# A change to a kernel

A Trainium2 kernel in raw Bass. Each change is traced through the code before it is run; then its result is given, and at the end why.

## The inputs

From the reference program:

~~~python
D_MODEL = 1024
BATCH = 1
SEQ = 256
DEPTH = 2
HEAD_DIM = 64
ATTN_HEADS = 8
ATTN_WIDTH = ATTN_HEADS * HEAD_DIM
GLA_HEADS = 4
GLA_DK = 64
GLA_DV = 128
GLA_K_WIDTH = GLA_HEADS * GLA_DK
GLA_V_WIDTH = GLA_HEADS * GLA_DV
GLA_GATE_RANK = 16
GLA_TAU = 16.0
GLA_CHUNK = 64
MIX_WIDTH = ATTN_WIDTH + GLA_V_WIDTH
IN_WIDTH = 3 * ATTN_WIDTH + 2 * GLA_K_WIDTH + 2 * GLA_V_WIDTH + GLA_GATE_RANK
D_FF = -(-8 * D_MODEL // (3 * 256)) * 256
ROPE_THETA = 500000.0
ROPE_DIM = HEAD_DIM // 4
DILATED_PATTERNS = ((128, 1), (512, 4), (2048, 16))
N_PATTERNS = len(DILATED_PATTERNS)
N_KEYS = DILATED_PATTERNS[0][0] // DILATED_PATTERNS[0][1] + 1
Q_BLOCK = 128
RMS_EPS = 1e-6
F32 = jnp.float32
DEPTH_2 = 1
N_HEADS_FOX = 8
N_HEADS_MOBA = 8
FOX_WIDTH = N_HEADS_FOX * HEAD_DIM
MOBA_WIDTH = N_HEADS_MOBA * HEAD_DIM
MIX_WIDTH_2 = FOX_WIDTH + MOBA_WIDTH
IN_WIDTH_2 = 3 * FOX_WIDTH + 3 * MOBA_WIDTH + N_HEADS_FOX
MOBA_BLOCK = 256
MOBA_TOPK = 3
MOBA_Q_CHUNK = 64
TOP_K = 4
def setup_inputs(seed=0):
    out = dict(first_inputs(seed))
    for name, value in second_inputs(seed + 1).items():
        if name != "x":
            out[name + "_2"] = value
    return out
def setup_inputs(seed=0):
    import zlib
    import numpy as np
    out = dict(_drawn_inputs(seed))
    spreads = {}
    factors = {'b_ada_2': 4.525,
     'g_pre_mix_2': 6.004,
     'g_post_mix_2': 5.861,
     'b_forget_2': 8.0,
     'rel_bias_2': 3.91,
     'g_pre_ffn_2': 2.726,
     'g_post_ffn_2': 8.0,
     'b_router_2': 6.478,
     'b_gate_up_2': 8.0,
     'b_down_2': 52.876}
    for name, (base, spread) in spreads.items():
        noise = np.random.default_rng([zlib.crc32(name.encode()), seed]).standard_normal(out[name].shape)
        drawn = base * np.exp(spread * noise) if base else spread * noise
        out[name] = jnp.asarray(drawn.astype(out[name].dtype))
    for name, factor in factors.items():
        out[name] = (out[name] * factor).astype(out[name].dtype)
    return out
~~~

## The kernel

This version passes the check below. Parts that the changes do not touch are left out, as marked.

~~~python
import math
from contextlib import ExitStack
import concourse.bass as bass
import numpy as np
from concourse import mybir
P = 128
S = 256
T = S // P
D = 1024
KD = D // P
L = 2
HD = 64
AH = 8
# ... lines 14 to 19 left out
FB = F // P
NE, TOPK = 32, 4
SLOTS = 64
PARTS = S // SLOTS
FIRST = 0, NE - 1
MIXED = -(-(NE + len(FIRST) * (PARTS - 1)) // 2)
SAME = S * TOPK // (SLOTS + 1)
# ... lines 27 to 30 left out
LISTED = 2 * (MIXED + SAME + 2)
UP_ROWS, DOWN_ROWS = 2, 4
# ... lines 33 to 42 left out
BANK = 512
SLOT = 4096
DENSE_SLOTS = 3
RING = 6
IN_CHUNKS, OUT_CHUNKS = 6, 2
GU_CHUNKS = FB // 2
DN_BLOCKS = 3
# ... lines 50 to 75 left out
def constants():
# ... lines 77 to 95 left out
    for t in range(T):
        to = slice(0, P) if t == 0 else slice(P, 3 * P)
# ... lines 98 to 133 left out
PER = dict(
    x_ready=2 * T, sq_post=2 * T, sq_pre=2 * T, rstd_post=2 * T, rstd_pre=2 * T, pre_ready=2 * T,
    sq_attn=1, sq_gla=1, rstd_attn=1, rstd_gla=1, mixed_ready=2, transposed_a=3, transposed_b=3,
    ht_act=6, ht_dve=6, gains_ready=1, post_gains=32, gate_weights=32,
# ... lines 138 to 150 left out
PERG = dict(
    sel_ready=1, selected=1, gathered=2, xt_act=1, xt_dve=1, wt_t=1, wt_ready=1, gu_ready=2, gu_drained=2,
# ... lines 153 to 164 left out
EXPERT_SLOT, SPARE_SLOT = (0, 1, 3, 4, 2, 5), (RING, RING + 1)
EXPERT_SLOTS = RING + len(SPARE_SLOT)
FIRST_UP, FIRST_DOWN = ((3, 4, 2, 5), (0, 1, 3, 4)), ((SPARE_SLOT[0], 2), (SPARE_SLOT[1], 5))
# ... lines 168 to 190 left out
EXPERT_PLAN = expert_slots()
# ... lines 192 to 201 left out
def program(nc, A, const, out):
    ctx = ExitStack()
    with ctx:
# ... lines 205 to 213 left out
        XN = sb("XN", [P, T, D])
# ... lines 215 to 237 left out
        PA, PB, PC, PD = (pb(n) for n in ("PA", "PB", "PC", "PD"))
        def k_(name, rows=P):
            a, b = CONST[name]
            return K[0:rows, a:b]
        ident = k_("ident")
# ... lines 243 to 261 left out
        INC_LAYER = [half_rows(ring_r[:, 5, 2 * D:3 * D]), ACTC[:, 4 * D // S:5 * D // S, :]]
        INC_BLOCK = [ACTC[:, 2 * D // S:3 * D // S, :], ACTC[:, 4 * D // S:5 * D // S, :]]
# ... lines 264 to 291 left out
        ROWS = XN[:, :, :].rearrange("p t (c r i) -> p t c r i", r=UP_ROWS, i=P)
        ht = lambda a, n: HT[:, :, :].rearrange("p c s -> p (c s)")[:, a:a + n]
        XT = ht(0, 1024).rearrange("p (c n) -> p c n", c=KD)
# ... lines 295 to 304 left out
        EXPERT_OF = ar(5 * S, LISTED)
        XL, GATED, SIG, ACTV = (gl(4 * D + BANK * n, BANK) for n in range(4))
        BD = prob[0:NE, 0:3, :].rearrange("p a n -> p (a n)")[:, 0:D]
        PARTED = ar(768, 2 * S).rearrange("p (u s) -> p u s", u=2)
        SLOT_OF, GATE_OF = (gl(6144 + T * LISTED * n, T * LISTED).rearrange("p (t n) -> p t n", t=T) for n in (0, 1))
        RK = gl(6432, T * P).rearrange("p (t n) -> p t n", t=T)
        GATE = gl(6688, T * P).rearrange("p (t n) -> p t n", t=T)
        PERM = gl(6944, LISTED)
# ... lines 313 to 316 left out
        LISTS = 4 + LISTED
# ... lines 318 to 328 left out
        S_ = {}
# ... lines 330 to 336 left out
        (rel_ready, small_loaded, dist_done, dist_copied, dist_stored, flipped_loaded, flipped_done, bias_b_ready,
# ... lines 338 to 340 left out
         items_ready, gated_rows, bias_coarse, bias_chosen, row_act, row_dve) = (sem(n) for n in (
# ... lines 342 to 353 left out
        def upto(name, l, k):
            return S_[name], l * PER[name] + k
        def pair_(name, G, k):
            return S_[name], G * PERG[name] + k
        def pair_counts(eng):
            eng.wait_ge(items_ready, 1)
            return (eng.value_load(items[0:1, LISTED:LISTED + 1], min_val=1, max_val=2),
                    eng.value_load(items[0:1, LISTED + 1:LISTED + 2], min_val=1, max_val=SAME - 1),
                    eng.value_load(items[0:1, LISTED + 2:LISTED + 3], min_val=1, max_val=2),
                    eng.value_load(items[0:1, LISTED + 3:LISTED + 4], min_val=1, max_val=MORE))
# ... lines 364 to 366 left out
        def split(l, k):
            width = SLOT
            if l is L or k < OUT:
                i, to = (IN_SPLIT_2 if l is L else IN_SPLIT)[k], DENSE_SLOTS + k % 2
            elif k == OUT:
                i, to = IN_CHUNKS + OUT_CHUNKS - 1, DENSE_SLOTS + 1
            else:
                n = k - GU
                i, to = IN_CHUNKS + OUT_CHUNKS + n, DENSE_SLOTS + n % 2
# ... lines 376 to 393 left out
        def layer_chunk(l, i):
            w = lambda name: A[name][bass.ds(l, 1), :, :].rearrange("l (c p) n -> p (l c) n", p=P)
            if i < IN_CHUNKS + OUT_CHUNKS:
                name, n = ("w_in", IN_ORDER[i]) if i < IN_CHUNKS else ("w_out", i - IN_CHUNKS)
                src, rows, width = w(name)[:, :, n * BANK:(n + 1) * BANK], KD, BANK
# ... lines 399 to 402 left out
            else:
                n = DN_BLOCKS * (i - IN_CHUNKS - OUT_CHUNKS - GU_CHUNKS)
                rows, width = min(DN_BLOCKS, FB - n), D
# ... lines 406 to 411 left out
        def _(sp):
# ... lines 413 to 428 left out
            for i in range(IN_CHUNKS + OUT_CHUNKS):
# ... lines 430 to 436 left out
                for h in range(2):
                    rows = slice(h * KD // 2, (h + 1) * KD // 2)
# ... lines 439 to 449 left out
            def expert(G, x):
# ... lines 451 to 467 left out
            last, late, early, later = pair_counts(sp)
            def load_mixed(G, start, plan, behind):
                slots = [s for s, _ in EXPERT_PLAN[plan]]
# ... lines 471 to 479 left out
            def load_one(G, start, plan, behind):
                slots = [s for s, _ in EXPERT_PLAN[plan]]
# ... lines 482 to 506 left out
        def _(pool):
# ... lines 508 to 527 left out
            with pool.Fori(0, L) as l:
# ... lines 529 to 548 left out
                pool.dma_start(POSTG[:, 0, :], row("mix_post_norm").broadcast_to((P, D))).then_inc(S_["post_gains"], 16)
                pool.dma_start(POSTG[:, 1, :], row("ffn_post_norm").broadcast_to((P, D))).then_inc(S_["post_gains"], 16)
# ... lines 551 to 566 left out
            for n in range(2):
                pool.dma_start(ADAROWS[:, n * D:(n + 1) * D], A["b_ada_2"][0:1, (3 * n + 2) * D:(3 * n + 3) * D]
                               .broadcast_to((P, D))).then_inc(ada_rows_loaded, 16)
            pool.dma_start(POSTG[:, 0, :], A["g_post_mix_2"].broadcast_to((P, D))).then_inc(gates_loaded, 16)
            pool.dma_start(POSTG[:, 1, :], A["g_post_ffn_2"].broadcast_to((P, D))).then_inc(gates_loaded, 16)
# ... lines 572 to 579 left out
            for part in range(PARTS):
                rows = A["b_gate_up_2"][0].rearrange("e (u h n) -> h e u n", u=2, h=2)[part % 2]
# ... lines 582 to 588 left out
        def _(act):
# ... lines 590 to 607 left out
            def fill_rows(l, t):
                act.wait_ge(*upto(("transposed_a", "transposed_b")[t], l, 3))
                for c in range(KD // 2):
                    rows, src = slice(t * P, (t + 1) * P), (PA, PB)[t][:, 0, c * P:(c + 1) * P]
# ... lines 612 to 617 left out
                last.then_inc(S_["ht_act"], 1)
            def fill_ht(l, n, halves=range(2)):
                for half in halves:
# ... lines 621 to 633 left out
                    last.then_inc(S_["ht_act"], 1)
            def coarse(l, k):
                i, w, _, to = split(l, k)
# ... lines 637 to 645 left out
                A_(to, w, ACT.Copy).then_inc(S_["w_coarse"], 1)
            def rows_coarse(l, n, parts):
                for half, to in enumerate(parts):
                    if half == 0:
                        act.wait_ge(*upto("ht_act", l, 2 * n + 2))
                        act.wait_ge(*upto("ht_dve", l, 2 * n + 2))
                    rows = KD // len(parts)
# ... lines 653 to 676 left out
            act.dma_start(brow[:, 0:NE], A["b_router_2"].broadcast_to((P, NE))).then_inc(small_loaded, 16)
            act.dma_start(brow[:, NE:NE + AH], A["b_forget_2"].broadcast_to((P, AH))).then_inc(small_loaded, 16)
            with act.Fori(0, L) as l:
# ... lines 680 to 683 left out
                A_(QRAW.rearrange("p b s -> p (b s)"), banks(PC), ACT.Copy).then_inc(S_["q_raw"], 1)
# ... lines 685 to 691 left out
                A_(KRAW.rearrange("p b s -> p (b s)"), banks(PA), ACT.Copy).then_inc(S_["k_raw"], 1)
                act.wait_ge(*upto("gv_proj", l, 1))
                A_(GV[:, 0, :], PC[:, 0, :], ACT.Copy).then_inc(S_["gv_ready"], 1)
# ... lines 695 to 706 left out
                A_(GKT.rearrange("p a s -> p (a s)"), PB[:, 1, :], ACT.Copy).then_inc(S_["gqk_ready"], 1)
                for h in range(AH):
# ... lines 709 to 715 left out
                    A_(prob[:, 2 + h % 2, :], PA[:, 0, 0:3 * P], ACT.Copy).then_inc(S_["probs_ready"], 1)
                    if h == 0:
                        act.wait_ge(*upto("gv_proj", l, 2))
                        A_(GV[:, 1, :], PA[:, 1, :], ACT.Copy).then_inc(S_["gv_ready"], 1)
                    if h == 3:
                        act.wait_ge(*upto("gr_proj", l, 1))
                        A_(GRS[:, 0, :], PA[:, 1, :], ACT.Copy).then_inc(S_["gr_ready"], 1)
# ... lines 723 to 755 left out
                A_(modc[:, bass.ds(l, 1), :], PC[:, 0:1, 0:2 * KD], ACT.Copy).then_inc(S_["ada_cols"], 1)
# ... lines 757 to 760 left out
            def take(pair, done, n, q, k, val):
                if q is not None:
                    act.wait_ge(*upto("q_proj", L, n))
                    A_(q.rearrange("p b s -> p (b s)"), banks(pair), ACT.Copy, scale=-SCALE).then_inc(S_["q_ready"], 1)
                elif k is not None:
                    act.wait_ge(*upto("k_proj", L, n))
                    A_(k.rearrange("p b s -> p (b s)"), banks(pair), ACT.Copy).then_inc(S_["k_ready"], 1)
                else:
                    act.wait_ge(*upto("v_proj", L, n))
                    for t in range(T):
                        last = A_(val[t], pair[:, t, :], ACT.Copy)
                    last.then_inc(S_["v_ready"], 1)
            def take_flipped(n):
                act.wait_ge(flipped_done, n + 1)
                act.wait_ge(gates_biased, 1)
                A_(BIAS_B.rearrange("p h n -> p (h n)")[:, n * D:(n + 1) * D], banks(PD), ACT.Copy).then_inc(bias_b_ready, 1)
# ... lines 777 to 784 left out
            A_(DIST, PD[0:AH, 0, :], ACT.Copy).then_inc(dist_copied, 1)
# ... lines 786 to 796 left out
            def take_half(b):
                act.wait_ge(*upto("k_proj", L, 2 + b))
                A_(KB[:, 2 * b:2 * b + 2, :].rearrange("p b s -> p (b s)"), PA[:, b, :], ACT.Copy).then_inc(S_["k_ready"], 1)
# ... lines 800 to 805 left out
            for h in range(2 * AH):
# ... lines 807 to 811 left out
                A_(prob[:, 2 + h % 2, :], PA[:, h % 2, 0:3 * P], ACT.Copy).then_inc(S_["probs_ready"], 1)
# ... lines 813 to 815 left out
            for t in range(T):
                act.wait_ge(*upto(("transposed_a", "transposed_b")[t], L, 4))
                A_(ROWS[:, t], banks((PC, PD)[t]).rearrange("p (c i r) -> p c r i", i=P, r=UP_ROWS), ACT.Copy)                     .then_inc(S_["ht_act"], 1)
            act.wait_ge(top_ready, 1)
            for t in range(T):
                A_(PROBS(t), TOP(t)[:, 0:TOPK], ACT.Exp, bias=TSUM(t, 0), accum_out=TSUM(t, 1))
            for t in range(T):
                last = A_(WEIGHT(t), LOG(t), ACT.Exp, bias=TSUM(t, 0))
            last.then_inc(top_exp, 1)
            act.wait_ge(*upto("ht_act", L, 4 + 2 * T))
# ... lines 826 to 837 stand in the diff
            last, late, early, later = pair_counts(act)
            pairs = early * 2 + later * 2 + late + last + (LEAD + 1)
            with act.Fori(0, pairs) as G:
                act.wait_ge(*pair_("wt_t", G, 1))
                A_(WT, PB[:, 1, 0:S], ACT.Copy).then_inc(S_["wt_ready"], 1)
                for x in range(2):
                    act.wait_ge(*pair_("gu_ready", G, x + 1))
                    if x:
                        act.wait_ge(*pair_("actv_ready", G, 1))
                    A_(SIG, (PA, PB)[x][:, 0, :], ACT.Sigmoid, scale=ALPHA).then_inc(S_["sig_ready"], 1)
                    if x:
                        take_rows(G + 1)
                    act.wait_ge(*pair_("act_t", G, x + 1))
                    A_(ATT[x], (PA, PB)[x][:, 0, :].rearrange("p (j h n) -> p j h n", j=4, n=SLOTS), ACT.Copy) \
                        .then_inc(S_["att_ready"], 1)
                act.wait_ge(*pair_("dn_half", G, 1))
                A_(YP[:, 0:BANK], PA[:, 0, :], ACT.Copy).then_inc(S_["yp_act"], 1)
            norms(L, 1, [pair_("combined", pairs, t + 1) for t in range(T)], POST_FFN, None)
        @block.vector
        def _(dve):
            v = nc.vector
            steps = [0]
            def then(l, ins):
                ins.then_inc(S_["dve_step"], 1)
                steps[0] += 1
                dve.wait_ge(*upto("dve_step", l, steps[0]))
# ... lines 864 to 866 left out
            def fill_rows(l, t):
                dve.wait_ge(*upto(("transposed_a", "transposed_b")[t], l, 3))
                for c in range(KD // 2, KD):
                    rows, src = slice(t * P, (t + 1) * P), (PA, PB)[t][:, 1, (c - KD // 2) * P:(c - KD // 2 + 1) * P]
                    if l is not L:
                        last = v.tensor_scalar(HTC[:, c, rows], src, GC[:, 2 * KD + c:2 * KD + c + 1], None, ALU.mult)
                    else:
                        last = v.tensor_scalar(HT[:, c, rows], src, cols[:, 2, c:c + 1], cols[:, 3, c:c + 1], ALU.mult, ALU.add)
# ... lines 875 to 877 left out
            def fill_fine(l, t):
                dve.wait_ge(*upto("ht_dve", l, 4 + t + 1))
                dve.wait_ge(*upto("ht_act", l, 4 + t + 1))
                for c in range(KD):
                    at = slice((c % 4) * P, (c % 4 + 1) * P)
# ... lines 883 to 886 left out
            def residual(l, n, post, pre):
                for t in range(T):
                    if t == 0 and l is not L:
                        dve.wait_ge(*upto("post_gains", l, 32))
                    dve.wait_ge(*upto("sq_post", l, T * n + t + 1))
                    then(l, v.tensor_tensor(XN[:, t, :], banks((PC, PD)[t]), POSTG[:, n, :], ALU.mult))
                    behind = t and n == 0
                    if behind and l is not L:
# ... lines 895 to 898 left out
                    if behind and l is L:
# ... lines 900 to 902 left out
                    if pre is not None:
                        normed(l, n + 1, pre, t)
            def fill_ht(l, n, halves=range(2)):
                for half in halves:
                    dve.wait_ge(*upto(("transposed_a", "transposed_b")[half], l, n + 1))
                    if half == 0 and l is not L:
                        dve.wait_ge(*upto("gains_ready", l, 1))
                    for b in range(2):
                        c, src = 4 * half + 2 + b, (PA, PB)[half][:, 1, b * S:(b + 1) * S]
                        if l is not L:
# ... lines 913 to 920 left out
            def rows_fine(l, n, rest, parts):
                dve.wait_ge(*upto("ht_coarse", l, n + 1))
                for half, rounding in enumerate(parts):
                    rows = slice(half * KD // len(parts), (half + 1) * KD // len(parts))
                    last = v.tensor_tensor(rest[:, rows, :], HT[:, rows, :], rounding, ALU.subtract)
# ... lines 926 to 930 left out
            def modulation(l, some):
                for s in some:
# ... lines 933 to 937 left out
                    else:
                        dve.wait_ge(*upto("ada_used", l, s))
                        ins = v.scalar_tensor_tensor(acc, w, cc[:, kc:kc + 1], acc, ALU.mult, ALU.add)
# ... lines 941 to 946 left out
            def rope(l, raw, rot, cos, sin, tmp, add, ready):
                dve.wait_ge(const_loaded, 16)
                dve.wait_ge(*upto(ready[0] + "_raw", l, 1))
                v.tensor_tensor(tmp, raw, times(k_(cos), 1, 4), ALU.mult).then_inc(S_["dve_step"], 1)
# ... lines 951 to 1015 left out
            with dve.Fori(0, L) as l:
# ... lines 1017 to 1068 left out
                then(l, last)
# ... lines 1070 to 1110 left out
            then(L, last)
# ... lines 1112 to 1130 left out
            v.tensor_tensor(LF[:, 0], PB[:, 0, 0:T * AH].rearrange("p (t h) -> p t h", t=T),
                            times(brow[:, NE:NE + AH], 1, T), ALU.add).then_inc(forget_in, 1)
            dve.wait_ge(forget_step, 3)
            then(L, v.tensor_scalar(LF[:, 0], LF[:, 0], 0.0, None, ALU.min))
# ... lines 1135 to 1140 left out
            for h in range(AH):
# ... lines 1142 to 1145 left out
                for t in range(T):
                    part = slice(0, P) if t == 0 else slice(P, 3 * P)
                    last = v.scalar_tensor_tensor(BIAS_F[:, h, part], row[:, 0:(t + 1) * P], LF[:, 2, t, h:h + 1],
                                                  k_("causal")[:, part], ALU.subtract, ALU.add)
# ... lines 1150 to 1154 left out
                if h == AH + 3:
                    dve.wait_ge(*upto("attended", L, AH))
                    reciprocals(L, 0)
                elif h in (AH + 5, AH + 7):
                    last = attended(0, PC, 0, ((h - AH - 5) // 2,))
            last.then_inc(S_["mixed_ready"], 1)
            dve.wait_ge(*upto("attended", L, 2 * AH))
            reciprocals(L, T * AH)
            attended(T * AH, PB, AW).then_inc(S_["mixed_ready"], 1)
# ... lines 1164 to 1174 stand in the diff
                last.then_inc(S_["sel_ready"], 1)
            for t in range(T):
                v.memset(PADDED(t)[:, NE:], LOWEST)
            dve.wait_ge(router_counts, 1)
            for t in range(T):
                last = v.tensor_tensor(LOG(t), PA[:, 0, t * NE:(t + 1) * NE], brow[:, 0:NE], ALU.add)
            then(L, last)
            for t in range(T):
                last = v.max(TOP(t), LOG(t))
            then(L, last)
            for t in range(T):
                last = v.memset(TOP(t)[:, TOPK:8], LOWEST)
            then(L, last)
            for t in range(T):
                last = v.match_replace(LEFT(t), TOP(t), PADDED(t), TAKEN)
            then(L, last)
            for t in range(T):
                last = v.tensor_tensor(MASK(t).rearrange("p (r e) -> p r e", e=NE), times(LEFT(t)[:, 0:NE], 1, PARTS),
# ... lines 1193 to 1195 left out
                last = v.tensor_scalar(TSUM(t, 0), TOP(t)[:, 0:1], -1.0, None, ALU.mult)
            last.then_inc(top_ready, 1)
            def flags():
                dve.wait_ge(mask_ready, 1)
                dve.wait_ge(router_counts, 2)
                count = PA[:, 0, 2 * NE:2 * NE + 1]
                then(L, v.tensor_tensor(OTHER[:, 0:1], count, k_("upto_full"), ALU.is_le))
                v.scalar_tensor_tensor(FLAGS[:, 0:1], count, k_("over"), OTHER[:, 0:1], ALU.is_gt, ALU.mult)
                v.tensor_tensor(FLAGS[:, 1:2], count, k_("over_full"), ALU.is_gt).then_inc(flags_ready, 1)
# ... lines 1205 to 1210 stand in the diff
                last.then_inc(routed, 1)
            flags()
            dve.wait_ge(top_exp, 1)
            for t in range(T):
                last = v.reciprocal(TSUM(t, 2), TSUM(t, 1))
            then(L, last)
            for t in range(T):
# ... lines 1218 to 1223 stand in the diff
            then(L, v.scalar_tensor_tensor(PLACES[:, 0:1], PB[:, 0, 0:1], k_("moved"), k_("place"), ALU.mult, ALU.add))
            more, total = OTHER[:, 8:8 + MORE], OTHER[:, 1:2]
            v.tensor_tensor(PLACES[:, 1:2], PLACES[:, 1:2], k_("odd"), ALU.add)
            v.tensor_scalar(more, k_("iota")[:, LEAD + 1:LEAD + 1 + MORE], 4.0, PLACES[:, 2:3], ALU.mult, ALU.is_lt)
            v.tensor_scalar(total, PLACES[:, 3:4], -2.0, 2.0, ALU.add, ALU.max)
            then(L, v.tensor_scalar(OTHER[:, 0:1], PLACES[:, 0:1], 2.0 * LEAD, 2.0, ALU.is_ge, ALU.mult))
            v.tensor_scalar(OTHER[:, 2:3], more[:, 1:2], 4.0, 2.0 * LEAD + 4, ALU.mult, ALU.add)
            v.tensor_scalar(OTHER[:, 3:4], more[:, 1:2], 4.0, 4.0, ALU.mult, ALU.add)
            v.tensor_reduce(OTHER[:, 7:8], more, X_AXIS, ALU.add)
            then(L, v.tensor_tensor(OTHER[:, 6:7], PLACES[:, 0:1], OTHER[:, 0:1], ALU.add))
            v.tensor_scalar(OTHER[:, 4:5], PLACES[:, 0:1], OTHER[:, 2:3], total, ALU.is_ge, ALU.mult)
            then(L, v.tensor_scalar(OTHER[:, 5:6], PLACES[:, 1:2], 2.0 * LEAD + 2, OTHER[:, 3:4], ALU.is_ge, ALU.mult))
# ... lines 1236 to 1239 left out
            then(L, v.tensor_tensor(PLACES[:, 1:2], PLACES[:, 1:2], OTHER[:, 5:6], ALU.add))
            v.tensor_scalar(PERM, k_("iota"), PLACES[:, 0:1], FLAGS[:, 0:1], ALU.is_equal, ALU.mult)
            then(L, v.tensor_scalar(OTHER, k_("iota"), PLACES[:, 1:2], FLAGS[:, 1:2], ALU.is_equal, ALU.mult))
            v.tensor_tensor(PERM, PERM, OTHER, ALU.add).then_inc(perm_ready, 1)
            v.tensor_tensor(TURNS, NPAIRS[:, 2:3], NPAIRS[:, 3:4], ALU.add)
            then(L, v.tensor_scalar(PAIRF[:, LEAD:MIXED], k_("pairs")[:, LEAD:MIXED], PLACES[:, 2:3], None, ALU.is_lt))
            then(L, v.tensor_reduce(UNTURNED, PAIRF[:, LEAD:MIXED], X_AXIS, ALU.add))
            then(L, v.scalar_tensor_tensor(NPAIRS[:, 0:1], TURNS, -2.0, UNTURNED, ALU.mult, ALU.add))
            v.tensor_copy(items[:, LISTED:LISTED + 4], NPAIRS)
            dve.wait_ge(items_done, 1)
# ... lines 1250 to 1267 stand in the diff
            select_biases(0)
            def items_pair(G, used):
                for x in range(2):
                    dve.wait_ge(*pair_("gu_ready", G, x + 1))
                    v.tensor_scalar(XL, (PA, PB)[x][:, 1, :], 1 - LIMIT, 1 + LIMIT, ALU.max, ALU.min).then_inc(S_["gu_drained"], 1)
                    dve.wait_ge(*pair_("gu_drained", G, x + 1))
                    dve.wait_ge(*pair_("sig_ready", G, x + 1))
                    v.scalar_tensor_tensor(GATED, (PA, PB)[x][:, 0, :], LIMIT, XL, ALU.min, ALU.mult).then_inc(S_["gated"], 1)
                    dve.wait_ge(*pair_("gated", G, x + 1))
                    if x:
                        dve.wait_ge(*pair_("act_t", G, 1))
                    v.scalar_tensor_tensor(ACTV, SIG, SIG_LIMIT, GATED, ALU.min, ALU.mult).then_inc(S_["actv_ready"], 1)
                    dve.wait_ge(*pair_("actv_ready", G, x + 1))
# ... lines 1281 to 1287 stand in the diff
            with dve.Fori(0, LEAD) as m:
                items_pair(m, m * CHUNKS_MIXED + CHUNKS_MIXED)
            items_pair(LEAD, LEAD_CHUNKS)
            with dve.Fori(0, early * 2) as k:
                items_pair(k + (LEAD + 1), k * CHUNKS_MIXED + (LEAD_CHUNKS + CHUNKS_MIXED))
            with dve.Fori(0, late) as h:
                items_pair(early * 2 + h + (LEAD + 1), early * 24 + h * CHUNKS_SAME + (LEAD_CHUNKS + CHUNKS_SAME))
            with dve.Fori(0, later * 2 + last) as k:
                items_pair(early * 2 + late + k + (LEAD + 1),
                           early * 24 + late * CHUNKS_SAME + k * CHUNKS_MIXED + (LEAD_CHUNKS + CHUNKS_MIXED))
            residual(L, 1, POST_FFN, None)
        @block.tensor
        def _(pe):
            mm = nc.tensor.matmul
            def keep_busy(bank, n):
                for _ in range(n):
                    mm(bank[:, 0:S], ident, K[:, 0:S], start=True, stop=True)
# ... lines 1305 to 1315 left out
            def transpose(t, c):
                pair, b = (PA, c) if c < KD // 2 else (PB, c - KD // 2)
                return nc.tensor.transpose(pair[:, b // 2, (b % 2) * S + t * P:(b % 2) * S + (t + 1) * P],
                                           XN[:, t, c * P:(c + 1) * P], ident)
            def transpose_mixed(l, half):
                if half == 0 and l is not L:
# ... lines 1322 to 1327 left out
            def transpose_rows(l, t):
                pe.wait_ge(*upto("pre_ready", l, T + t + 1))
                for c in range(KD):
                    last = nc.tensor.transpose((PA, PB)[t][:, c // 4, (c % 4) * P:(c % 4 + 1) * P],
                                               XN[:, t, c * P:(c + 1) * P], ident)
                last.then_inc(S_[("transposed_a", "transposed_b")[t]], 1)
            def ht_ready(l, n, c):
                if c % 4 == 0:
                    pe.wait_ge(*upto("ht_act", l, 2 * n + c // 4 + 1))
                    pe.wait_ge(*upto("ht_dve", l, 2 * n + c // 4 + 1))
            def project_t(l, i, pair, done, blocks=range(4)):
                w = weights(l, i)
                w = w.rearrange("p (c n) -> p c n", n=BANK)
                for b in blocks:
# ... lines 1342 to 1347 left out
            def project_t_split(l, k, pair, done, blocks=range(4)):
# ... lines 1349 to 1352 left out
                for b in blocks:
                    acc, dims = pair[:, b // 2, (b % 2) * S:(b % 2 + 1) * S], slice(b * P, (b + 1) * P)
                    for c in range(KD):
                        whole = (INC_BLOCK if l is L else INC_LAYER)[2 * c // KD][:, c % (KD // 2), :]
# ... lines 1357 to 1360 left out
            def project_split(l, k, pair, done, tiles=range(T), between=None):
                pe.wait_ge(*upto("w_fine", l, k + 1))
                if k == 0 and l is not L:
                    pe.wait_ge(*upto("ht_fine", l, 1))
                for t in tiles:
                    if t and between is not None:
# ... lines 1367 to 1370 left out
            def split_product(l, k, acc, t, c):
                wf, wc = (w.rearrange("p (c n) -> p c n", n=BANK) for w in split(l, k)[2:])
                rows, whole = slice(t * P, (t + 1) * P), (INC_BLOCK if l is L else INC_LAYER)[2 * c // KD]
                mm(acc, whole[:, c % (KD // 2), rows], wc[:, c, :], start=c == 0, stop=False)
                mm(acc, whole[:, c % (KD // 2), rows], wf[:, c, :], start=False, stop=False)
                return mm(acc, INF[:, c, rows], wc[:, c, :], start=False, stop=c == KD - 1)
            def project_dealt(l, first, n):
                for u in range(first, first + n):
# ... lines 1379 to 1388 left out
            def project_out(l):
# ... lines 1390 to 1409 left out
                for t in range(T):
                    acc, rows = (PC, PD)[t][:, 1, :], slice(t * P, (t + 1) * P)
# ... lines 1412 to 1450 left out
            def attend(l, h, val=None, pair=PC):
                pe.wait_ge(*upto("probs_ready", l, h + 1))
                pt = prob[:, 2 + h % 2, :]
                to = slice(h % AH * HD, (h % AH + 1) * HD)
# ... lines 1455 to 1457 left out
                mm(pair[:, 1, to], pt[:, 2 * P:3 * P], val[1], start=False, stop=True).then_inc(S_["attended"], 1)
            def level(l, n):
# ... lines 1460 to 1464 left out
                for a in range(GH // 2):
                    for t in range(T):
                        for r in range(2):
                            dims, cols, to = slice(r * HD, (r + 1) * HD), slice(t * P, (t + 1) * P), (2 * t + a) * P
# ... lines 1469 to 1478 left out
            nc.tensor.transpose(PD[:, 0, 0:NROWS], GROWS, ident[0:NROWS, 0:NROWS]).then_inc(gains_t, 1)
            pe.wait_ge(filled, 2)
            with pe.Fori(0, L) as l:
# ... lines 1482 to 1535 left out
                for i in range(GU_CHUNKS):
# ... lines 1537 to 1540 left out
                    for t in range(T):
                        acc = gate_up_bank(i)[:, t, :].rearrange("p (u n) -> p u n", u=2)
                        rows = slice(t * P, (t + 1) * P)
                        if i == 0:
                            pe.wait_ge(*upto("ht_act", l, 4 + t + 1))
# ... lines 1546 to 1559 left out
                for tiles, blocks in (*((t, range(DN_BLOCKS)) for t in one), (both, range(DN_BLOCKS, tail)),
# ... lines 1561 to 1563 left out
                    for f in blocks:
# ... lines 1565 to 1576 left out
                        for t in tiles:
                            rows = slice(t * P, (t + 1) * P)
                            for n in range(2):
                                acc, at = (PC, PD)[t][:, n, :], slice(n * BANK, (n + 1) * BANK)
                                mm(acc, ACTC[:, f, rows], wc[:, at], start=f == 0, stop=False)
                                mm(acc, ACTC[:, f, rows], wf[:, at], start=False, stop=False)
                                last = mm(acc, ACTF[:, f, rows], wc[:, at], start=False, stop=f == FB - 1)
# ... lines 1584 to 1589 left out
                keep_busy(PB[:, 1, :], 7)
# ... lines 1591 to 1593 left out
            def flip(n):
# ... lines 1595 to 1599 left out
                for b in range(2):
                    at = (2 * n + b) * BANK
                    last = mm(PD[:, b, :], k_("flip"), FLIPPED.rearrange("p h n -> p (h n)")[:, at:at + BANK], start=True,
# ... lines 1603 to 1612 left out
            mm(PD[0:AH, 0, :], REL[:, :], k_("bucket", BUCKETS + 1), start=True, stop=True).then_inc(dist_done, 1)
            project_t_split(L, 0, PA, "k_proj")
            pe.wait_ge(log_forget, 1)
            upto_, lf = k_("upto"), LF[:, 0]
# ... lines 1617 to 1629 left out
            for h in range(AH):
                row = (PD, PB)[h // 4][:, h % 4 // 2, (h % 2) * S:(h % 2 + 1) * S]
                w = [lf[:, t, h:h + 1].broadcast_to((P, P)) for t in range(T)]
# ... lines 1633 to 1655 left out
            for t in range(T):
                keep_busy(PB[:, 1, :], (0, 3)[t])
                transpose_rows(L, t)
                keep_busy((PB, PA)[t][:, 1, :], (9, 1)[t])
                for c in (c + h for c in range(KD // 2) for h in (0, KD // 2)):
                    if t == 0:
                        pe.wait_ge(*upto("ht_act", L, 4 + t + 1))
# ... lines 1663 to 1665 left out
                    else:
                        pe.wait_ge(*upto(("ht_act", "ht_dve")[c // (KD // 2)], L, 4 + t + 1))
                    last = mm(PA[:, 0, t * NE:(t + 1) * NE], HT[:, c, t * P:(t + 1) * P], WR[:, c, :], start=c == 0,
# ... lines 1669 to 1671 left out
            for t in range(T):
                for c in range(KD):
                    last = nc.tensor.transpose(banks((PC, PD)[t])[:, c * P:(c + 1) * P], HT[:, c, t * P:(t + 1) * P], ident)
                last.then_inc(S_[("transposed_a", "transposed_b")[t]], 1)
            keep_busy(PA[:, 1, :], 3)
            pe.wait_ge(mask_ready, 1)
            mm(PA[:, 0, 0:NE], k_("before"), MASK(0)[:, 0:NE], start=True, stop=True)
            mm(PA[:, 0, NE:2 * NE], ones[:, :], MASK(0)[:, 0:NE], start=True, stop=False)
            mm(PA[:, 0, NE:2 * NE], k_("before"), MASK(1)[:, 0:NE], start=False, stop=True)
            for t in range(T):
                last = mm(PA[:, 0, 2 * NE:2 * NE + 1], MASK(t), ones[:, 0:1], start=t == 0, stop=t == T - 1)
            last.then_inc(router_counts, 1)
            pe.wait_ge(flags_ready, 1)
# ... lines 1685 to 1714 stand in the diff
                    for u in range(2):
                        for h in range(2):
                            at = (c % 2) * 2 * D + (2 * u + h) * BANK
                            last = mm((PA, PB)[x][h * SLOTS:(h + 1) * SLOTS, u, :], XT[:, c, x * SLOTS:(x + 1) * SLOTS],
                                      expert_slot[slot][:, at:at + BANK], start=c == 0, stop=c == KD - 1)
                return last
            def gate_up_bias(G, x):
                pe.wait_ge(bias_chosen, G * 2 + x + 1)
                for u in range(2):
                    last = mm((PA, PB)[x][:, u, :], BIAS_OF[x], BIAS[:, u * BANK:(u + 1) * BANK], start=False,
                              stop=True, skip_group_check=True)
                last.then_inc(S_["gu_ready"], 1)
            def transpose_gated(G, x):
                pe.wait_ge(*pair_("actv_ready", G, x + 1))
                for j in range(DOWN_ROWS):
                    last = nc.tensor.transpose((PA, PB)[x][:, 0, j * P:(j + 1) * P],
                                               ACTV.rearrange("a (p r) -> a r p", r=DOWN_ROWS)[:, j, :], ident)
                last.then_inc(S_["act_t"], 1)
            def transpose_weights(G):
                pe.wait_ge(*pair_("xt_dve", G, 1))
# ... lines 1735 to 1748 stand in the diff
                    gate_up_bias(G, x)
            def one_expert(G, slots, loaded):
                transpose_weights(G)
                for k in range(4):
                    for x in range(2):
                        if k == 0 and x == 1:
                            pe.wait_ge(*pair_("wt_ready", G, 1))
                        last = gate_up_chunk(x, k, slots[k], loaded[k])
# ... lines 1757 to 1761 left out
            def down(slots, loaded, used, between=None):
                def product(q, j, n):
                    for x in range(2):
                        last = mm((PA, PB)[n][x * SLOTS:(x + 1) * SLOTS, 0, :], ATT[x][:, j, q, :],
                                  expert_slot[slots[q][x]][:, j * D + n * BANK:j * D + (n + 1) * BANK],
                                  start=q + j == 0, stop=q + j == 4)
                    return last
                for q in range(2):
                    if q and between is not None:
                        between()
                    for x in range(2):
                        pe.wait_ge(efull[slots[q][x]], loaded[q][x])
# ... lines 1774 to 1784 left out
            def items_pair(G, gate_ups, ups, downs):
                pe.wait_ge(*pair_("xt_act", G, 1))
                gate_ups(G, *ups)
                pe.wait_ge(*pair_("sel_ready", G + 1, 1))
                gather(0)
                pe.wait_ge(*pair_("gu_drained", G, 2))
                gather(1, range(1))
                transpose_gated(G, 1)
                gather(1, range(1, KD // 2))
                pe.wait_ge(*pair_("att_ready", G, 2))
                down(*downs)
                for n in range(2):
                    pe.wait_ge(*pair_(("yp_act", "yp_dve")[n], G, 1))
                    for t in range(T):
                        last = mm((PC, PD)[t][:, n, :], WT[:, t * P:(t + 1) * P], YP[:, n * BANK:(n + 1) * BANK], start=False,
# ... lines 1800 to 1819 stand in the diff
                values = [single_pairs * 16 + (loops + 16 * (n - 1)) if s in singles and single_pairs is not None else loops + 16 * n
                          for s, n in EXPERT_PLAN[plan]]
                return slots, values
            def mixed_pair(G, plan, loops=0, single_pairs=None, between=None):
                slots, values = fills(plan, loops, single_pairs)
                items_pair(G, two_experts, (slots, values), (*down_pairs(slots, values, 2), 2, between))
            def same_pair(G, plan, loops=0):
# ... lines 1827 to 1832 stand in the diff
                    for n in range(2):
                        mm((PC, PD)[t][:, n, :], PARTED[0:NE, 1, t * P:(t + 1) * P], BD[:, n * BANK:(n + 1) * BANK], start=False,
                           stop=True, skip_group_check=True)
            for m in range(1, LEAD):
                mixed_pair(m, ("lead", m), between=down_biases if m == 1 else None)
            same_pair(LEAD, "first_single")
            with pe.Fori(0, early) as k:
                for x in range(2):
                    mixed_pair(k * 2 + (LEAD + 1 + x), ("early", x), k * 48)
            with pe.Fori(0, late) as h:
                same_pair(early * 2 + h + (LEAD + 1), "single", early * 48 + h * 16 - 48)
            with pe.Fori(0, later) as k:
                for x in range(2):
                    mixed_pair(early * 2 + late + k * 2 + (LEAD + 1 + x), ("later", x), early * 48 + k * 48 - 48, late)
            with pe.Fori(0, last) as k:
                mixed_pair(early * 2 + later * 2 + late + k + (LEAD + 1), "last", early * 48 + later * 48 + k * 32 - 96, late)
# ... lines 1849 to 1852 left out
def kernel(**inputs):
# ... lines 1854 to 1857 left out
    for name in _INS:
        a = np.ascontiguousarray(inputs[name])
        arrays[name] = a
        A[name] = nc.dram_tensor(name, a.shape, mybir.dt.from_np(a.dtype), kind="ExternalInput").ap()
# ... lines 1862 to 1866 left out
~~~

## The check

Each version is built for the chip and then run in the instruction-level simulator with its race detector on. The run must end, and the outputs must be finite and agree with the reference within bounds. A version can fail by a data race, a semaphore race, a deadlock, NaN or inf, wrong values, a read of memory that it has not written, or a refusal by the build. The simulator fills memory that was never written with NaN and refuses most reads of bytes that still belong to an earlier tile.

## Change 1, to the kernel above

~~~diff
--- before.py
+++ after.py
@@ -826,12 +826,12 @@
             for t in range(T):
                 last = A_(banks((PC, PD)[t]).rearrange("p (c n) -> p c n", n=P), times(ident, 1, KD), ACT.Copy, scale=0.0)
             last.then_inc(zeroed_parted, 1)
-            act.wait_ge(parted_t, 1)
-            A_(PARTED.rearrange("p u s -> p (u s)"), PB[:, 1, :], ACT.Copy).then_inc(zeroed_parted, 1)
             def take_rows(G):
                 act.wait_ge(*pair_("gathered", G, 1))
                 A_(XT[:, 0:KD // 2, :].rearrange("p c n -> p (c n)"), PA[:, 1, :], ACT.Copy).then_inc(S_["xt_act"], 1)
             take_rows(0)
+            act.wait_ge(parted_t, 1)
+            A_(PARTED.rearrange("p u s -> p (u s)"), PB[:, 1, :], ACT.Copy).then_inc(zeroed_parted, 1)
             act.wait_ge(biases_loaded, 16 * PARTS)
             A_(BIAS[:, 0:BANK], BIASES[:, 0:BANK], ACT.Copy)
             A_(BIAS[:, BANK:D], BIASES[:, BANK:D], ACT.Identity, bias=1.0).then_inc(bias_coarse, 1)
@@ -1164,11 +1164,16 @@
             fill_ht(L, 1)
             residual(L, 0, POST_MIX, PRE_FFN)
             fill_rows(L, T - 1)
+            FIRST_PAIR = 0
+            first_two = slice(FIRST[0], NE, FIRST[1] - FIRST[0])
             def select(G, slot_of, gate_of):
                 for t in range(T):
                     last = v.tensor_tensor(SELG[:, t], times(k_("iota")[:, 1:1 + SLOTS], 1, 2),
                                            times(slot_of(t), 2, SLOTS), ALU.is_equal)
                 last.then_inc(S_["selected"], 1)
+                if G is not FIRST_PAIR:
+                    weigh(G, gate_of)
+            def weigh(G, gate_of):
                 dve.wait_ge(*pair_("selected", G, 1))
                 for t in range(T):
                     last = v.tensor_tensor(WG[:, t], SELG[:, t], times(gate_of(t), 2, SLOTS), ALU.mult)
@@ -1205,6 +1210,7 @@
                 for t in range(T):
                     last = v.scalar_tensor_tensor(RK[:, t, 0:NE], PA[:, 0, t * NE:(t + 1) * NE], 1.0, MASK(t)[:, 0:NE], ALU.add, ALU.mult)
                 then(L, last)
+                select(FIRST_PAIR, lambda t: RK[:, t, first_two], None)
                 for t in range(T):
                     for r in range(1, PARTS):
                         last = v.tensor_scalar(RK[:, t, r * NE:(r + 1) * NE], RK[:, t, 0:NE], float(-r * SLOTS), None, ALU.add)
@@ -1218,6 +1224,12 @@
                 last = v.scalar_tensor_tensor(GATE[:, t, :].rearrange("p (r e) -> p r e", e=NE), times(WEIGHT(t), 1, PARTS),
                                               TSUM(t, 2), MASK(t).rearrange("p (r e) -> p r e", e=NE), ALU.mult, ALU.mult)
             last.then_inc(gated_rows, 1)
+            dve.wait_ge(gated_rows, 1)
+            weigh(FIRST_PAIR, lambda t: GATE[:, t, first_two])
+            def take_rows(G, rows):
+                dve.wait_ge(*pair_("gathered", G, 2))
+                v.tensor_copy(XT[:, KD // 2:KD, :].rearrange("p c n -> p (c n)"), rows).then_inc(S_["xt_dve"], 1)
+            take_rows(FIRST_PAIR, PA[:, 0, :])
             dve.wait_ge(routed, 1)
             dve.wait_ge(router_counts, 3)
             v.tensor_copy(PLACES[:, 1:4], PB[:, 0, 1:4])
@@ -1250,18 +1262,14 @@
             v.tensor_copy(items[0:1, 0:LISTED], PB[0:1, 0, 4:4 + LISTED]).then_inc(items_ready, 1)
             v.tensor_copy(SLOT_OF, PB[:, 0, LISTS:LISTS + T * LISTED].rearrange("p (t n) -> p t n", t=T))
             then(L, v.tensor_copy(GATE_OF, PB[:, 0, LISTS + T * LISTED:LISTS + 2 * T * LISTED].rearrange("p (t n) -> p t n", t=T)))
-            def take_rows(G):
-                dve.wait_ge(*pair_("gathered", G, 2))
-                v.tensor_copy(XT[:, KD // 2:KD, :].rearrange("p c n -> p (c n)"), PB[:, 1, :]).then_inc(S_["xt_dve"], 1)
-            select(0, lambda t: SLOT_OF[:, t, 0:2], lambda t: GATE_OF[:, t, 0:2])
-            then(L, v.tensor_copy(EXPERT_OF, PB[:, 0, 4:4 + LISTED]))
+            v.tensor_copy(EXPERT_OF, PB[:, 0, 4:4 + LISTED]).then_inc(items_ready, 1)
+            dve.wait_ge(items_ready, 2)
             last, late, early, later = pair_counts(dve)
             def select_biases(G):
                 for x in range(2):
                     v.scalar_tensor_tensor(BIAS_OF[x], k_("expert").broadcast_to((P, P)), EXPERT_OF[:, bass.ds(2 * G + x, 1)], k_("bias_to"),
                                            ALU.is_equal, ALU.mult).then_inc(bias_chosen, 1)
             half = slice(P // 2, P)
-            take_rows(0)
             dve.wait_ge(bias_coarse, 1)
             v.tensor_tensor(BIAS[half, 0:BANK], BIASES[half, 0:BANK], BIAS[half, 0:BANK], ALU.subtract)
             v.scalar_tensor_tensor(BIAS[half, BANK:D], BIASES[half, BANK:D], 1.0, BIAS[half, BANK:D], ALU.add, ALU.subtract)
@@ -1281,7 +1289,7 @@
                     if x == 0:
                         dve.wait_ge(*pair_("wt_t", G, 1))
                         select(G + 1, lambda t: SLOT_OF[:, t, bass.ds(2 * G + 2, 2)], lambda t: GATE_OF[:, t, bass.ds(2 * G + 2, 2)])
-                take_rows(G + 1)
+                take_rows(G + 1, PB[:, 1, :])
                 dve.wait_ge(S_["chunk_used"], used)
                 v.tensor_copy(YP[:, BANK:D], PB[:, 0, :]).then_inc(S_["yp_dve"], 1)
                 select_biases(G + 1)
@@ -1685,30 +1693,29 @@
             mm(PB[:, 0, 0:1], k_("before"), FLAGS[:, 0:1], start=True, stop=True)
             mm(PB[:, 0, 1:2], k_("before_pair"), FLAGS[:, 1:2], start=True, stop=True)
             mm(PB[:, 0, 2:4], ones[:, :], FLAGS, start=True, stop=True).then_inc(router_counts, 1)
-            pe.wait_ge(routed, 1)
             keep_busy(PA[:, 1, :], 3)
-            pe.wait_ge(gated_rows, 1)
-            for t in range(T):
-                nc.tensor.transpose(PB[:, 1, t * P:(t + 1) * P], RK[:, t, :], ident)
-                last = nc.tensor.transpose(PB[:, 1, S + t * P:S + (t + 1) * P], GATE[:, t, :], ident)
-            last.then_inc(parted_t, 1)
-            def gather(q, blocks=range(KD // 2)):
+            def gather(q, blocks=range(KD // 2), to=(PA[:, 1, :], PB[:, 1, :])):
                 for c in blocks:
                     d = KD // 2 * q + c
                     for t in range(T):
-                        last = mm((PA, PB)[q][:, 1, c * P:(c + 1) * P], ROWS[:, t, d // UP_ROWS, d % UP_ROWS, :],
+                        last = mm(to[q][:, c * P:(c + 1) * P], ROWS[:, t, d // UP_ROWS, d % UP_ROWS, :],
                                   SELG[:, t].rearrange("p e n -> p (e n)"), start=t == 0, stop=t == T - 1)
                 if c == KD // 2 - 1:
                     last.then_inc(S_["gathered"], 1)
-            pe.wait_ge(*upto("ht_act", L, 4 + 2 * T))
-            keep_busy(PA[:, 1, :], 4)
-            pe.wait_ge(zeroed_parted, 2)
-            pe.wait_ge(perm_ready, 1)
-            for u in range(2):
-                for t in range(T):
-                    mm(PB[:, 0, LISTS + (T * u + t) * LISTED:LISTS + (T * u + t + 1) * LISTED], PARTED[:, u, t * P:(t + 1) * P], PERM,
-                       start=True, stop=True)
-            mm(PB[:, 0, 4:4 + LISTED], k_("expert").broadcast_to((P, P)), PERM, start=True, stop=True).then_inc(items_done, 1)
+            def parts():
+                pe.wait_ge(gated_rows, 1)
+                for t in range(T):
+                    nc.tensor.transpose(PB[:, 1, t * P:(t + 1) * P], RK[:, t, :], ident)
+                    last = nc.tensor.transpose(PB[:, 1, S + t * P:S + (t + 1) * P], GATE[:, t, :], ident)
+                last.then_inc(parted_t, 1)
+            def lists():
+                pe.wait_ge(zeroed_parted, 2)
+                pe.wait_ge(perm_ready, 1)
+                for u in range(2):
+                    for t in range(T):
+                        mm(PB[:, 0, LISTS + (T * u + t) * LISTED:LISTS + (T * u + t + 1) * LISTED], PARTED[:, u, t * P:(t + 1) * P],
+                           PERM, start=True, stop=True)
+                mm(PB[:, 0, 4:4 + LISTED], k_("expert").broadcast_to((P, P)), PERM, start=True, stop=True).then_inc(items_done, 1)
             def gate_up_chunk(x, k, slot, loaded):
                 pe.wait_ge(efull[slot], loaded)
                 for c in (2 * k, 2 * k + 1):
@@ -1735,14 +1742,19 @@
                 for t in range(T):
                     last = nc.tensor.transpose(PB[:, 1, t * P:(t + 1) * P], WG[:, t].rearrange("p e n -> p (e n)"), ident)
                 last.then_inc(S_["wt_t"], 1)
-            def two_experts(G, slots, loaded):
+            def two_experts(G, slots, loaded, first=False):
                 for x in range(2):
                     if x == 1:
                         pe.wait_ge(*pair_("wt_ready", G, 1))
+                        if first:
+                            pe.wait_ge(items_ready, 2)
                     for k in range(4):
                         last = gate_up_chunk(x, k, slots[4 * x + k], loaded[4 * x + k])
                         last.then_inc(S_["chunk_used"], 1)
                         if x == 0 and k == 1:
+                            if first:
+                                pe.wait_ge(*pair_("sel_ready", G, 1))
+                                lists()
                             transpose_weights(G)
                         if x == 1 and k == 1:
                             transpose_gated(G, 0)
@@ -1800,20 +1812,20 @@
                                   stop=True, skip_group_check=True)
                         if n == 1:
                             last.then_inc(S_["combined"], 1)
-            pe.wait_ge(zeroed_parted, 1)
-            keep_busy(PA[:, 1, :], 4)
-            pe.wait_ge(*pair_("sel_ready", 0, 1))
+            pe.wait_ge(*upto("ht_act", L, 4 + 2 * T))
+            pe.wait_ge(*pair_("selected", 0, 1))
             gather(0)
-            gather(1)
+            gather(1, to=(None, PA[:, 0, :]))
+            parts()
+            pe.wait_ge(*pair_("xt_dve", 0, 1))
             def first_pair():
                 up = FIRST_UP[0] + FIRST_UP[1]
                 ups = (up, [16 * up[:n + 1].count(s) for n, s in enumerate(up)])
                 downs = [[16 * FIRST_LOADS[s] for s in pair] for pair in FIRST_DOWN]
-                items_pair(0, two_experts, ups, (FIRST_DOWN, downs, 2))
+                items_pair(0, two_experts, (*ups, True), (FIRST_DOWN, downs, 2))
             def down_pairs(slots, values, x_of):
                 return ([[slots[4 + q]] * 2 for q in range(2)], [[values[4 + q]] * 2 for q in range(2)]) if x_of == 1 else \
                     ([slots[8 + 2 * q:10 + 2 * q] for q in range(2)], [values[8 + 2 * q:10 + 2 * q] for q in range(2)])
-            last, late, early, later = pair_counts(pe)
             singles = [s for s, _ in EXPERT_PLAN["single"]]
             def fills(plan, loops, single_pairs):
                 slots = [s for s, _ in EXPERT_PLAN[plan]]
@@ -1827,6 +1839,7 @@
                 slots, values = fills(plan, loops, None)
                 items_pair(G, one_expert, (slots, values), (*down_pairs(slots, values, 1), 1))
             first_pair()
+            last, late, early, later = pair_counts(pe)
             def down_biases():
                 pe.wait_ge(narrow_loaded, 48)
                 for t in range(T):
~~~

### Trace

1. The hunks in order.
- ACT: `take_rows(0)` (PA bank 1 to XT first half) moves ahead of `wait_ge(parted_t, 1)` and the PARTED copy from PB bank 1.
- DVE: `select` is split. SELG and `selected` stay, WG and `sel_ready` move to `weigh`, and `first_two` is added.
- DVE `flags`: pair 0's SELG comes from RK columns 0 and 31 before the RK parts r>=1.
- DVE: after `gated_rows`, `weigh(0)` reads GATE and `take_rows` reads PA bank 0 into XT second half.
- DVE: the old select and take are dropped, EXPERT_OF now increments `items_ready` to 2, and in the loop `take_rows` gets PB bank 1.
- PE: the waits on `routed`, `zeroed_parted` 1 and `sel_ready` 0 before the first gather go. `gather` gets `to`, and `parts` and `lists` become functions.
- PE: `two_experts` gets `first`, calling `lists()` after x=0, k=1 and waiting for `items_ready` 2 before x=1.
- PE: the prologue is rearranged, and `pair_counts(pe)` follows `first_pair()`.

2. ACT. Does an operation hold up the PE while ACT waits in `take_rows(0)`? ACT has by then issued ROWS (`ht_act`), both Exp groups (`top_exp`) and the zeroing of PC and PD. It needs `gathered` 1. The PE needs for that `ht_act` and `selected` 1. DVE's path to `selected` needs `mask_ready` and `router_counts` 2, neither of which follows ACT's new wait. `top_ready` also comes earlier on DVE than `flags()`. No cycle.

3. First selection, values. `first_two = slice(0, 32, 31)` names columns 0 and 31, two elements, so `times(..., 2, SLOTS)` has the former [P, 2] operand. RK there is `(count + 1) * MASK`, that is 1, 2, ... for routed tokens and 0 otherwise. Iota columns 1 to 64 select ranks 1 to 64, which is part r=0, since part r subtracts `r * 64`. Rank 65 and above match nothing here and go to later parts. The old source was list places 0 and 1, filled through PERM. Do these hold experts 0 and 31? The columns of the `place` constant are left out. `FIRST = 0, NE - 1`, and `first_pair` uses fixed slots and counts from FIRST_UP before any list, so the weights of that pair were already fixed. Nothing printed contradicts it.

4. First selection, order. `then(L, last)` separates the RK write from the SELG read. SELG is read by the PE after `pair_("selected", 0, 1)`. `G is not FIRST_PAIR` is false only for the literal 0 call. Later calls pass `m + 1` or `LEAD + 1`, so they weigh at once as before. `weigh(0)` waits for `selected` 1 and, by `wait_ge(gated_rows, 1)`, for GATE. GATE columns 0 and 31 are part 0's gates, agreeing with the selection.

5. Is anything still using SELG's, WG's or XT's bytes at the earlier write? XT is `ht(0, 1024)`, over HT. The last PE reads of HT are the router products and the ROWS transposes. They precede the `router_counts` products in PE order, and the Trainium skill's TensorE page says matmuls complete in program order. `selected` comes after DVE's wait on `router_counts` 2. So a gather, and XT after it, follows those reads. The definitions of SELG, WG, OTHER and the router temporaries are left out, so no overlap with them can be shown.

6. PA bank 0. The counts at PA[:, 0, 0:65] are overwritten by `gather(1, to=(None, PA[:, 0, :]))`. DVE reads that range for LOG, `count` and RK. All are issued before the select, and `then(L, last)` waits for the RK write that read them last. The PE waits for `selected`. ACT reads bank 1 on `gathered` 1 while the PE writes bank 0. DVE reads bank 0 on `gathered` 2 while the PE moves to PB. Engines use different banks at each time. Each 128-column block starts at t=0 and ends at t=1 before the next start clears bits, so sums are kept.

7. PA reuse. First gate-up chunks for x=0 write PA banks 0 and 1 with start. Before them stand `wait_ge(*pair_("xt_dve", 0, 1))` and, in `items_pair`, `pair_("xt_act", G, 1)`. Both drains are covered, and so are XT's halves as the stationary operand.

8. `parts()`. The wait on `routed` is gone. Are RK parts 1 to 3 ready? DVE issues them with `routed` on the last, then waits for later steps and writes GATE with `gated_rows`. The Trainium skill calls the VectorE queue strict FIFO, and here `then` waits for the reciprocal between them. The PE's `gated_rows` wait follows both. The transposes fill PB bank 1, while DVE reads only PB[:, 0, 0:4]; separate banks.

9. Does `parts` need something blocked? DVE increments `gated_rows` before its own `gathered` 2 wait, and the PE issues both gathers before waiting for `gated_rows`. Closed.

10. `lists()`. PE: chunks k=0, 1 of x=0 use PA, then `sel_ready` 1 (from `weigh(0)`), `zeroed_parted` 2 and `perm_ready`. ACT gives `zeroed_parted` 2 after `parted_t`, given before `first_pair`. DVE reaches `perm_ready` after `take_rows`, `routed` and `router_counts` 3, all supplied earlier. List products write PB[:, 0, 4:...], and DVE's reads of PB[:, 0, 0:4] precede PERM through `then`. Closed.

11. `transpose_weights(0)` writes PB[:, 1, 0:256]. ACT's PARTED copy of that bank is complete by the wait on `zeroed_parted` 2. WG is complete by `sel_ready` 1. ACT's WT copy from bank 1 meets DVE's list copies from bank 0: different banks.

12. x=0 ends with `gate_up_bias`, needing `bias_chosen` 1. DVE: `items_done`, copies, `items_ready` 2, counts, `bias_coarse`. ACT gives `bias_coarse` after `biases_loaded`, before its main loop. The pool's waits for that load are left out, but every semaphore printed is still incremented. Then for x=1 the PE writes PB banks 0 and 1: `wt_ready` covers ACT's read of bank 1, and `items_ready` 2, on the last of DVE's copies out of bank 0, covers SLOT_OF, GATE_OF and EXPERT_OF.

13. Is `items_ready` now ambiguous? Increment 1 is the `items` copy and increment 2 the EXPERT_OF copy, both on DVE's in-order queue. `pair_counts` waits for 1 and reads only `items`. The second cannot precede the first. DVE reads EXPERT_OF after waiting for 2. SLOT_OF precedes GATE_OF's `then`.

14. Loads. FIRST_UP puts slots 3 and 4 in both halves, so refills need `chunk_used` from x=0, k=0 and 1. Those are issued before `lists()`, with `loaded` 16 then 32. The lists need no such load. SP's lead loads need `items_ready`, which DVE gives without `efull`. The PE loads its counts after `first_pair`, whose arguments use none of them.

15. PC and PD. The removed `zeroed_parted` 1 wait stood before the accumulation with start=False, but the wait for 2 ahead of it already implied it. Those products now follow the wait for 2 in `lists()`. The HT transposes into PC and PD ended before `ht_act`. The seed is zero, the one value the Trainium skill's PSUM page calls safe with either state of the bits.

16. Later pairs: `take_rows(G + 1, PB[:, 1, :])` and the default `to` restore the old banks. `gather(1, range(1))` does not reach c=3, so `gathered` still rises by 2 per pair.

17. Weighing: every printed dependency closes. The riskiest new access is the gather into PA bank 0 over the counts, closed by `pe.wait_ge(*pair_("selected", 0, 1))`, with the PB bank 0 reuse closed by `items_ready` 2 next. The residual risk is the left-out placement of SELG and WG, written earlier than before. The forecast is a pass.

Verdict before the run: it passes the check (chance of passing: 80 in 100).

### Result

The version passed the check.

## Why change 1 passed

A near version deadlocked:

~~~text
DeadlockException: Deadlock detected!
simulate(): machine quiescent with 13 timeline(s) still parked — deadlock:
  Core 0: PE waits for DVE, DVE waits for PE.
  The program has branches, so an instruction said to be still to come may never run.
  Core 0: PE is stuck at I-7018 (TensorLoad, kernel.py:360): items_ready (Sem234) is 0 and must be >= 1. DVE I-3872 (TensorCopy, kernel.py:1262) would add 1, but DVE is stuck at it; 1 more instruction would add to it.
  Core 0: DVE is stuck at I-3872 (TensorCopy, kernel.py:1262): items_done (Sem233) is 0 and must be >= 1. PE I-7079 (Matmult, kernel.py:1718) would add 1, but comes 34 instructions after I-7018, where PE is stuck.
[cut]
~~~

From that version to this one:

~~~diff
--- before.py
+++ after.py
@@ -1827,5 +1827,4 @@
                 return ([[slots[4 + q]] * 2 for q in range(2)], [[values[4 + q]] * 2 for q in range(2)]) if x_of == 1 else \
                     ([slots[8 + 2 * q:10 + 2 * q] for q in range(2)], [values[8 + 2 * q:10 + 2 * q] for q in range(2)])
-            last, late, early, later = pair_counts(pe)
             singles = [s for s, _ in EXPERT_PLAN["single"]]
             def fills(plan, loops, single_pairs):
@@ -1841,4 +1840,5 @@
                 items_pair(G, one_expert, (slots, values), (*down_pairs(slots, values, 1), 1))
             first_pair()
+            last, late, early, later = pair_counts(pe)
             def down_biases():
                 pe.wait_ge(narrow_loaded, 48)
~~~

The easiest place to break was the PE's read of the pair counts. `pair_counts` begins with `eng.wait_ge(items_ready, 1)`. DVE gives that count on `v.tensor_copy(items[0:1, 0:LISTED], PB[0:1, 0, 4:4 + LISTED])`, after `dve.wait_ge(items_done, 1)`. The increment of `items_done` ends the last product of `lists()`, which this change moves into `two_experts(..., first=True)`, inside `first_pair()`.

The PE must therefore issue `lists()`, inside `first_pair()`, before any of its waits for `items_ready`; the wait for 2 inside `two_experts` stands after `lists()`. Placing `last, late, early, later = pair_counts(pe)` after `first_pair()` keeps this right. The first pair uses fixed slots and counts, so it needs none of the four values.

The near version differs only in having that line ahead of `first_pair()`. Its message shows the cycle: PE at I-7018 (TensorLoad) waits for `items_ready`, DVE at I-3872 waits for `items_done`, and the PE Matmult I-7079 that would raise it comes 34 instructions after I-7018. The rule comes from the code and the message: an engine cannot pass a wait whose increment depends on its own later instruction.

ACT also calls `pair_counts`, but the work `lists()` needs from it, the PARTED copy with `zeroed_parted`, stands before that call. The pass is a simulator result; the chip was not run.

The trace in hindsight. The forecast was right. Step 14 touched the deciding line: the PE "loads its counts after first_pair, whose arguments use none of them". It did not trace the cycle from `items_ready` through `items_done` to `lists()`, and step 17 ranked a bank reuse as the riskiest place instead.

One false step: step 4 says "Later calls pass `m + 1` or `LEAD + 1`". The calls after the lead pairs pass other values, such as `k + (LEAD + 1) + 1`; none is the literal 0, so its conclusion stands. Step 14 is also incomplete where it says that DVE gives `items_ready` "without efull": DVE itself waits on no `efull`, but it waits for `items_done`, and `lists()` now follows two gate-up chunks that wait for `efull[3]` and `efull[4]`. The first loads of those two slots must therefore not depend on `items_ready`.

Step 3 rested on the left-out `place` constant, step 5 on left-out buffer placements, step 12 on left-out pool waits and step 14 on left-out SP waits. The pass settles these doubts for the simulated run only.

To carry over. When a change moves the instructions that produce a value into a later function on an engine, check that no wait for something derived from that value, such as `pair_counts(pe)`, still stands before that function on the same engine.
